# A change to a kernel

A Trainium2 kernel in Tile for eight cores. Each change is traced through the code before it is run; then its result is given, and at the end why.

## The inputs

From the reference program:

~~~python
D_MODEL = 1024
BATCH = 1
SEQ = 256
DEPTH = 1
A_HEAD_DIM = 64
A_HEADS = D_MODEL // A_HEAD_DIM
A_GROUP_SIZE = 4
A_KV_HEADS = A_HEADS // A_GROUP_SIZE
A_WIDTH = A_HEADS * A_HEAD_DIM
A_KV_WIDTH = A_KV_HEADS * A_HEAD_DIM
CMP_BLOCK = 32
CMP_STRIDE = 16
SEL_BLOCK = 64
N_SELECT = 16
WINDOW = 512
Q_BLOCK = 128
FORCE_SCORE = 1.0e4
POOL_WINDOWS = (2, 4, 8, 16)
B_WIDTH = D_MODEL
POOL_GROUP = B_WIDTH // len(POOL_WINDOWS)
HG_EXPAND = 128
C_WIDTH = D_MODEL
HG_HEADS = C_WIDTH // HG_EXPAND
HG_VDIM = C_WIDTH // HG_HEADS
HG_CHUNK = 64
N_BRANCH = 3
BRANCH_WIDTH = D_MODEL
NORM_EPS = 1e-6
SPLIT_SIZES = (
    A_WIDTH,
    A_KV_WIDTH, A_KV_WIDTH,
    A_KV_WIDTH, A_KV_WIDTH,
    A_KV_WIDTH, A_KV_WIDTH,
    3 * A_HEADS,
    A_WIDTH,
    B_WIDTH, B_WIDTH,
    C_WIDTH, C_WIDTH, C_WIDTH, C_WIDTH,
    N_BRANCH * D_MODEL,
)
SPLIT_POINTS = tuple(int(v) for v in np.cumsum(SPLIT_SIZES)[:-1])
N_IN = int(sum(SPLIT_SIZES))
_drawn_inputs = setup_float32
def setup_float32(seed: int = 0) -> dict:
    key = jax.random.key(0)
    ks = jax.random.split(key, 14)
    def nrm(k, shape, s):
        return jax.random.normal(k, shape, jnp.float32) * s
    return {
        'x': nrm(ks[0], (BATCH, SEQ, D_MODEL), 1.0),
        'pre_norm': 1.0 + nrm(ks[1], (DEPTH, D_MODEL), 0.05),
        'w_in': nrm(ks[2], (DEPTH, D_MODEL, N_IN), D_MODEL ** -0.5),
        'cmp_pe_k': nrm(ks[3], (DEPTH, CMP_BLOCK, A_HEAD_DIM), 0.1),
        'cmp_pe_v': nrm(ks[4], (DEPTH, CMP_BLOCK, A_HEAD_DIM), 0.1),
        'cmp_w_k': nrm(ks[5], (DEPTH, CMP_BLOCK, A_HEAD_DIM, A_HEAD_DIM), (CMP_BLOCK * A_HEAD_DIM) ** -0.5),
        'cmp_w_v': nrm(ks[6], (DEPTH, CMP_BLOCK, A_HEAD_DIM, A_HEAD_DIM), (CMP_BLOCK * A_HEAD_DIM) ** -0.5),
        'pool_w': nrm(ks[7], (DEPTH, len(POOL_WINDOWS), POOL_GROUP, POOL_GROUP), POOL_GROUP ** -0.5),
        'pool_scale': 1.0 + nrm(ks[8], (DEPTH, B_WIDTH), 0.1),
        'hgrn_lb_logits': nrm(ks[9], (DEPTH, C_WIDTH), 1.0),
        'hgrn_norm': 1.0 + nrm(ks[10], (DEPTH, C_WIDTH), 0.05),
        'w_branch': nrm(ks[11], (DEPTH, N_BRANCH, BRANCH_WIDTH, D_MODEL), BRANCH_WIDTH ** -0.5),
        'w_out': nrm(ks[12], (DEPTH, D_MODEL, D_MODEL), D_MODEL ** -0.5),
        'post_norm': 1.0 + nrm(ks[13], (DEPTH, D_MODEL), 0.05),
    }
def setup_float32(seed=0):
    import zlib
    import numpy as np
    out = dict(_drawn_inputs(seed))
    spreads = {}
    factors = {}
    for name, (base, spread) in spreads.items():
        noise = np.random.default_rng([zlib.crc32(name.encode()), seed]).standard_normal(out[name].shape)
        drawn = base * np.exp(spread * noise) if base else spread * noise
        out[name] = __import__('jax').numpy.asarray(drawn.astype(out[name].dtype))
    for name, factor in factors.items():
        out[name] = (out[name] * factor).astype(out[name].dtype)
    return out
def setup_inputs():
    return {k: jnp.asarray(v).astype(jnp.bfloat16) for k, v in setup_float32(0).items()}
~~~

## The kernel

This version passes the check below.

~~~python
from contextlib import ExitStack
import numpy as np
import ml_dtypes
from concourse import mybir
import concourse.bass as bass
BF = mybir.dt.bfloat16
F32 = mybir.dt.float32
ET = mybir.EngineType
AF = mybir.ActivationFunctionType
OP = mybir.AluOpType
AX = mybir.AxisListType
NEG = -1.0e30
GROUP = [list(range(8))]
bf = ml_dtypes.bfloat16
COL_Q, COL_KV, COL_GATE, COL_SA = 0, 1024, 2560, 2608
COL_BV, COL_BS, COL_CQ, COL_CF, COL_CI, COL_CS, COL_MG = 3632, 4656, 5680, 6704, 7728, 8752, 9776
LEVELS = [64, 32, 16, 8, 4, 2, 1]
def input_shard_spec():
    return {"w_branch": (None, None, None, ("core_a", "core_b", "hbm"))}
def _pool_consts():
    s = np.arange(256)[:, None]
    t = np.arange(256)[None, :]
    own, prev = np.zeros((4, 2, 128, 128)), np.zeros((4, 2, 16, 128))
    for g, w in enumerate((2, 4, 8, 16)):
        m = ((s <= t) & (s > t - w)) / np.minimum(t + 1, w) - (s == t)
        for a in range(2):
            own[g, a] = m[a * 128:(a + 1) * 128, a * 128:(a + 1) * 128]
        prev[g, 1] = m[112:128, 128:256]
    return own.reshape(1024, 128).astype(bf), prev.reshape(128, 128).astype(bf)
def _level_masks():
    s = np.arange(128)[:, None]
    t = np.arange(128)[None, :]
    secs = [(s > t)]
    for h in LEVELS:
        b = 2 * h
        same = (s // b) == (t // b)
        right = (t % b) >= h
        m = same & np.where(right, ((s % b) >= h) & (s <= t), ((s % b) < h) & (s > t))
        secs.append(m)
    secs.append(s <= t)
    e = np.concatenate(secs, axis=1)
    am = []
    for h in LEVELS:
        b = 2 * h
        tr = np.array([x for x in range(128) if x % b >= h])[None, :]
        am.append(((s // b) == (tr // b)) & ((s % b) < h))
    return np.concatenate([e] + am, axis=1).astype(np.float32).astype(bf)
def kernel(tc, ins, outs):
    nc = tc.nc
    V, S, G, T, Y = nc.vector, nc.scalar, nc.gpsimd, nc.tensor, nc.sync
    st = ExitStack()
    with st:
        st.enter_context(nc.allow_low_precision("bf16 operands"))
        st.enter_context(nc.allow_non_contiguous_dma("small strided loads"))
        P1 = st.enter_context(tc.sbuf_pool(name="sb", bufs=1))
        PS = [st.enter_context(tc.psum_pool(name=f"ps{i}", bufs=4)) for i in range(2)]
        turn_of = [0]
        def ps(dt=F32, k=None):
            if k is None:
                k = turn_of[0] = 1 - turn_of[0]
            return PS[k].tile([128, 512 if dt == F32 else 1024], dt, name="ps", tag="ps")
        def sb(shape, dt, name):
            return P1.tile(shape, dt, name=name)
        c_id = nc.inline_tensor(np.eye(128).astype(bf), name="c_id")
        c_pl, c_pp = (nc.inline_tensor(c, name=n) for c, n in zip(_pool_consts(), ("c_pl", "c_pp")))
        c_lv = nc.inline_tensor(_level_masks(), name="c_lv")
        x = sb([128, 2, 1024], BF, "x")
        xv = ins["x"][0].rearrange("(a p) d -> p a d", p=128)
        wv = ins["w_in"][0].rearrange("(k p) n -> p k n", p=128)
        ident = sb([128, 128], BF, "ident")
        xg = sb([128, 2, 1024], BF, "xg")
        hT = sb([128, 8, 256], BF, "hT")
        grow = hT[0:32, 0:4, :].rearrange("p a b -> p (a b)")
        sm1 = sb([128, 128], BF, "sm1")
        G.memset(sm1[:], 0.0)
        pgain = sb([128, 128], BF, "pgain")
        ac = sb([128, 192], BF, "ac")
        wkk, wcc = sb([128, 8, 128], BF, "wkk"), sb([128, 8, 128], BF, "wcc")
        wvg = sb([128, 8, 140], BF, "wvg")
        wq, wsa = sb([128, 8, 256], BF, "wq"), sb([128, 8, 256], BF, "wsa")
        wcf, wcq, wci, wcs = (sb([128, 8, 256], BF, n) for n in ("wcf", "wcq", "wci", "wcs"))
        wbv, wbs, pw = ([sb([128, k, 256], BF, f"{n}{a}") for a in range(2)] for n, k in (("wbv", 8), ("wbs", 8), ("pw", 2)))
        pg, pp = ([sb([128, 128], BF, f"{n}{a}") for a in range(2)] for n in ("pg", "pp"))
        cw = {n: sb([128, 17, 64], BF, "cw" + n) for n in "kv"}
        for n in "kv":
            G.memset(cw[n][:, 16, :], 0.0)
        lv = sb([128, 1152], BF, "lv")
        lw = sb([128, 448], BF, "lw")
        wmg = sb([128, 3, 8, 128], BF, "wmg")
        wb = sb([128, 3, 8, 128], BF, "wb")
        wo = sb([128, 8, 128], BF, "wo")
        pad = sb([128, 64], BF, "pad")
        psb = sb([128, 2], BF, "psb")
        def w_in(out, col, n):
            return lambda: Y.dma_start(out=out, in_=wv[:, :, col:col + n])
        def plain(out, in_):
            return lambda: Y.dma_start(out=out, in_=in_)
        def branch(n):
            src = ins["w_branch"][0, n]
            if n == 2:
                return plain(wb[:, 2], src.rearrange("(j p) d -> p j d", p=128))
            return plain(wb[:, n].rearrange("p (g c) d -> p g (c d)", c=2), src.rearrange("(g p c) d -> p g (c d)", p=128, c=2))
        st.enter_context(tc.manual_schedule(engines={ET.SP}))
        for arm in tc.SwitchCoreId([ET.SP], n=256):
            rank = arm.logical % 8
            g = rank // 2
            loads = [
                plain(x[:, 0], xv[:, 0]),
                plain(grow, ins["pre_norm"][0:1, :].broadcast_to([32, 1024])),
                plain(x[:, 1], xv[:, 1]),
            ]
            a = rank % 2
            small_b = [
                w_in(wbv[a][:], COL_BV + g * 256, 256),
                plain(pw[a][:], ins["pool_w"][0, g].rearrange("(k p) d -> p k d", p=128)),
                plain(pg[a][:], c_pl[g * 256 + a * 128:g * 256 + (a + 1) * 128, :]),
                plain(pp[a][0:16, :], c_pp[g * 32 + a * 16:g * 32 + (a + 1) * 16, :]),
            ]
            gate_b = w_in(wbs[a][:], COL_BS + g * 256, 256)
            scale_b = plain(psb[:], ins["pool_scale"][0, g * 256:(g + 1) * 256].rearrange("(p c) -> p c", c=2))
            if a == 0:
                mine = [
                    w_in(wkk[:, :, 0:64], COL_KV + 2 * 256 + g * 64, 64),
                    w_in(wkk[:, :, 64:128], COL_KV + 4 * 256 + g * 64, 64),
                    w_in(wq[:], COL_Q + g * 256, 256),
                    plain(sm1[0:16, :], ins["cmp_pe_k"][0].rearrange("(j q) d -> j (q d)", q=2)),
                    plain(sm1[64:80, :], ins["cmp_pe_v"][0].rearrange("(j q) d -> j (q d)", q=2)),
                    plain(sm1[80:96, 64:128], ins["cmp_pe_v"][0].rearrange("(j q) d -> j q d", q=2)[:, 0, :]),
                    w_in(wcc[:, :, 0:64], COL_KV + g * 64, 64),
                    w_in(wcc[:, :, 64:128], COL_KV + 256 + g * 64, 64),
                    plain(cw["k"][:, 0:16], ins["cmp_w_k"][0].rearrange("(j q) d e -> (q d) j e", q=2)),
                    scale_b,
                    plain(pad[0:2, :], c_id[0:2, 0:64]),
                    small_b[0],
                    w_in(wvg[:, :, 0:64], COL_KV + 3 * 256 + g * 64, 64),
                    w_in(wvg[:, :, 64:128], COL_KV + 5 * 256 + g * 64, 64),
                    w_in(wvg[:, :, 128:140], COL_GATE + g * 12, 12),
                    plain(cw["v"][:, 0:16], ins["cmp_w_v"][0].rearrange("(j q) d e -> (q d) j e", q=2)),
                    w_in(wsa[:], COL_SA + g * 256, 256),
                    *small_b[1:],
                    gate_b,
                ]
            else:
                mine = [
                    w_in(wcf[:], COL_CF + g * 256, 256),
                    plain(sm1[96:98, :], ins["hgrn_norm"][0].rearrange("(a p) -> a p", p=128)[2 * g:2 * g + 2, :]),
                    scale_b,
                    plain(lv[:], c_lv[:, 0:1152]),
                    w_in(wcq[:], COL_CQ + g * 256, 256),
                    plain(lw[:], c_lv[:, 1152:1600]),
                    w_in(wci[:], COL_CI + g * 256, 256),
                    *small_b,
                    w_in(wcs[:], COL_CS + g * 256, 256),
                    gate_b,
                ]
            mine += [plain(pad[2 * i:2 * i + 2, :], c_id[0:2, 0:64]) for i in range(20 - len(mine))]
            loads += mine
            loads += [w_in(wmg[:, n], COL_MG + n * 1024 + rank * 128, 128) for n in range(3)]
            loads += [branch(0), branch(2), branch(1)]
            for f in loads:
                f()
        mhalf = sb([128, 256], F32, "mhalf")
        wz = sb([128, 512], BF, "wz")
        def rsqrt(out, in_, scale, eps, eng=G):
            eng.tensor_scalar(out, in_, scale, eps, OP.mult, OP.add)
            G.tensor_tensor(out, out, mhalf[:, 0:out.shape[-1]], OP.pow)
        ss = sb([128, 2], F32, "ss")
        junk = sb([128, 2, 1024], BF, "junk")
        rs = sb([128, 2], F32, "rs")
        dg = sb([128, 2, 128], BF, "dg")
        cols = sb([128, 128], BF, "cols")
        gb = sb([128, 512], BF, "gb")
        ALL = {ET.Activation, ET.PE, ET.DVE, ET.Pool}
        st.enter_context(tc.manual_schedule(engines=ALL))
        V.memset(wz[:], 0.0)
        one = sb([32, 128], BF, "one")
        V.memset(one[:], 1.0 / 32)
        G.memset(mhalf[:], -0.5)
        eps = sb([128, 1], F32, "eps")
        G.memset(eps[:], 1e-6)
        G.memset(ident[:], 0.0)
        G.affine_select(out=ident[:], in_=ident[:], compare_op=OP.not_equal, fill=1.0, base=0, pattern=[[-1, 128]], channel_multiplier=1)
        G.memset(ac[:], 0.0)
        G.affine_select(out=ac[:, 0:128], in_=ac[:, 0:128], compare_op=OP.is_ge, fill=NEG, base=0, pattern=[[-1, 128]], channel_multiplier=1)
        G.affine_select(out=ac[:, 128:192], in_=ac[:, 128:192], compare_op=OP.is_ge, fill=NEG, base=-31, pattern=[[128, 2], [-16, 32]], channel_multiplier=1)
        tick, tock = sb([128, 32], F32, "tick"), sb([128, 32], F32, "tock")
        def level(n, i0=0, eng=G.tensor_copy):
            for i in range(i0, i0 + n):
                V.memset(tick[:, i:i + 1], 0.0)
                eng(tock[:, i:i + 1], tick[:, i:i + 1])
        def role_x(table):
            S.preload_act_table_set(table)
            p = ps()
            gbs = []
            for i in range(9):
                n = 400 if i == 5 else 512
                T.matmul(p[:, 0:n], wz[:, 0:128], wz[:, 0:n], start=True, stop=True)
                if i == 5:
                    for j in range(2):
                        gbs.append(ps())
                        T.matmul(gbs[j][:], one[:], grow[:, j * 512:(j + 1) * 512], start=True, stop=True)
            for a in range(2):
                S.activation(junk[:, a], x[:, a], AF.Square, accum_out=ss[:, a:a + 1])
                rsqrt(rs[:, a:a + 1], ss[:, a:a + 1], 1.0 / 1024, 1e-6)
            def gain(a, j, g):
                c = slice(j * 512, (j + 1) * 512)
                V.tensor_tensor(xg[:, a, c], x[:, a, c], g, OP.mult)
            def diag(a):
                V.tensor_scalar(dg[:, a], ident[:], rs[:, a:a + 1], None, OP.mult)
            gain(0, 0, gbs[0][:])
            gain(0, 1, gbs[1][:])
            S.copy(gb[:], gbs[1][:])
            diag(0)
            gain(1, 0, gbs[0][:])
            diag(1)
            gain(1, 1, gb[:])
            parts = {}
            for a in range(2):
                for i in range(2):
                    p = parts[a, i] = ps()
                    for k in range(4):
                        T.matmul(p[:, k * 128:(k + 1) * 128], xg[:, a, (4 * i + k) * 128:(4 * i + k + 1) * 128], dg[:, a], start=True, stop=True)
            for a in range(2):
                for i, copy in enumerate((V.tensor_copy if a else S.copy, S.copy)):
                    copy(hT[:, 4 * i:4 * i + 4, a * 128:(a + 1) * 128], parts[a, i][:].rearrange("p (k t) -> p k t", k=4))
        o_ac = [sb([128, 2, 128], BF, f"o_ac{a}") for a in range(2)]
        o_b = sb([128, 2, 128], BF, "o_b")
        sg = sb([128, 3, 256], F32, "sg")
        def projT(out, w):
            for k in range(8):
                T.matmul(out, w(k), hT[:, k, :], start=(k == 0), stop=(k == 7))
        def projM(out, w, a):
            for k in range(8):
                T.matmul(out, hT[:, k, a * 128:(a + 1) * 128], w(k), start=(k == 0), stop=(k == 7))
        def small_cols():
            p = ps(BF)
            T.transpose(p[:, 0:128], sm1[:], ident[:])
            V.tensor_copy(cols[:], p[:, 0:128])
        def silu_z(w, z):
            for c in range(2):
                projT(z[:, c * 256:(c + 1) * 256], lambda k: w[:, k, c * 128:(c + 1) * 128])
        def silu_gate(w, name, z=None, n=256):
            if z is None:
                z = ps()
                silu_z(w, z)
            t = sb([128, 2 * n], F32, name + "_t")
            S.activation(t[:], z[:, 0:2 * n], AF.Tanh, scale=0.5)
            g = sb([128, 2, n], F32, name)
            V.scalar_tensor_tensor(g[:].rearrange("p a b -> p (a b)"), t[:], 1.0, z[:, 0:2 * n], OP.add, OP.mult)
            return g
        mz = {}
        def merge_p(n, part):
            if part == 0:
                mz[n] = ps()
            for k in range(4 * part, 4 * part + 4):
                T.matmul(mz[n][:, 0:256], wmg[:, n, k, :], hT[:, k, :], start=(k == 0), stop=(k == 7))
            if part == 1:
                S.activation(sg[:, n, :], mz[n][:, 0:256], AF.Tanh, scale=0.5)
        def merge_gate(n):
            merge_p(n, 0)
            merge_p(n, 1)
        class PoolB:
            def __init__(self, a):
                self.a, self.t0 = a, 112 * a
                self.n = 128 + 16 * a
                self.vT = sb([128, 2, self.n], BF, f"b_vT{a}")
                self.m = sb([128, 256], BF, f"b_m{a}")
                self.mp = sb([128, 256], BF, f"b_mp{a}")
                self.psc = sb([128, 2], F32, f"b_psc{a}")
            def v_p(self, c):
                if c == 0:
                    self.pv = ps(k=0)
                for k in range(8):
                    T.matmul(self.pv[:, c * self.n:(c + 1) * self.n], wbv[self.a][:, k, c * 128:(c + 1) * 128],
                             hT[:, k, self.t0:256 - 128 * (1 - self.a)], start=(k == 0), stop=(k == 7))
            def v_c(self, copy):
                copy(self.vT[:].rearrange("p c t -> p (c t)"), self.pv[:, 0:2 * self.n])
            def v(self, copy):
                self.v_p(0)
                self.v_p(1)
                self.v_c(copy)
            def mix(self, copy):
                p = ps()
                for c in range(2):
                    T.matmul(p[:, 0:256], self.vT[:, c, self.n - 128:self.n], pw[self.a][:, c, :], start=(c == 0), stop=(c == 1))
                copy(self.m[:], p[:, 0:256])
                if self.a:
                    p = ps()
                    for c in range(2):
                        T.matmul(p[0:16, 0:256], self.vT[:, c, 0:16], pw[self.a][:, c, :], start=(c == 0), stop=(c == 1))
                    copy(self.mp[0:16, :], p[0:16, 0:256])
            def scale(self):
                V.tensor_scalar(self.psc[:], psb[:], 0.5, None, OP.mult)
            def z_p(self, c):
                if c == 0:
                    self.zb = ps()
                for k in range(8):
                    T.matmul(self.zb[:, c * 128:(c + 1) * 128], wbs[self.a][:, k, c::2],
                             hT[:, k, self.a * 128:(self.a + 1) * 128], start=(k == 0), stop=(k == 7))
            def z(self):
                self.z_p(0)
                self.z_p(1)
            def gate(self):
                self.g = silu_gate(None, f"gb{self.a}", self.zb, 128)
            def pool_p(self):
                self.pp = p = ps()
                for c in range(2):
                    o = p[:, c * 128:(c + 1) * 128]
                    T.matmul(o, self.m[:, c::2], pg[self.a][:], start=True, stop=not self.a)
                    if self.a:
                        T.matmul(o, self.mp[0:16, c::2], pp[self.a][0:16, :], start=False, stop=True)
            def pool(self):
                p = self.pp
                for c in range(2):
                    V.scalar_tensor_tensor(o_b[:, c, :], p[:, c * 128:(c + 1) * 128], self.psc[:, c:c + 1], self.g[:, c, :], OP.mult, OP.mult)
        def role_a():
            m_q = ac[:, 0:128]
            m_c = ac[:, 128:192].rearrange("p (t c) -> p t c", t=2)
            kz = sb([128, 2, 2, 256], BF, "kz")
            G.memset(kz[:], 0.0)
            ckp = sb([128, 2, 4, 32], BF, "ckp")
            G.memset(ckp[:], 0.0)
            xk = sb([128, 16, 16], BF, "xk")
            G.memset(xk[:], 0.0)
            xvv = sb([128, 19, 32], BF, "xvv")
            G.memset(xvv[:], 0.0)
            vaug = sb([128, 2, 2, 65], BF, "vaug")
            G.memset(vaug[:], 1.0)
            cvb = sb([128, 4, 65], BF, "cvb")
            G.memset(cvb[:], 0.0)
            for h in range(4):
                G.memset(cvb[h * 32:(h + 1) * 32, h, 64:65], 1.0)
            p = ps()
            for a in range(2):
                t = slice(a * 128, (a + 1) * 128)
                for k in range(8):
                    T.matmul(p[:, t], wkk[:, k, :], hT[:, k, t], start=(k == 0), stop=(k == 7))
            for i in range(2):
                V.tensor_copy(kz[0:64, i, 0, :], p[i * 64:(i + 1) * 64, 0:256])
                S.copy(kz[64:128, i, 1, :], p[i * 64:(i + 1) * 64, 0:256])
            qT = sb([128, 2, 256], BF, "qT")
            for c in range(2):
                p = ps()
                projT(p[:, 0:256], lambda k: wq[:, k, c * 128:(c + 1) * 128])
                (V.tensor_copy, S.copy)[c](qT[:, c, :], p[:, 0:256])
            small_cols()
            mall = [sb([128, 2, 4], F32, f"mall{a}") for a in range(2)]
            rmp = {}
            def row_max_s(a, i, cs=(0, 1)):
                if a == 0:
                    p = ps(k=1)
                    pv = p[:].rearrange("p (h k) -> p h k", h=4)
                for c in cs:
                    if a == 0:
                        rmp[a, i, c] = p
                        T.matmul(pv[:, 2 * c:2 * c + 2], qT[:, c, 0:128], kz[:, i, :, 0:128], start=True, stop=False)
                        T.matmul(pv[:, 2 * c:2 * c + 2], ident[:], m_q.unsqueeze(1).broadcast_to([128, 2, 128]), start=False, stop=True)
                    else:
                        rmp[a, i, c] = p = ps(k=1)
                        pv = p[:].rearrange("p (h k) -> p h k", h=2)
                        T.matmul(pv, qT[:, c, 128:256], kz[:, i], start=True, stop=False)
                        T.matmul(pv[:, :, 128:256], ident[:], m_q.unsqueeze(1).broadcast_to([128, 2, 128]), start=False, stop=True)
            nb = [sb([128, 2, 4], F32, f"nb{a}") for a in range(2)]
            pq = [sb([128, 2, 4, 128 * (a + 1)], BF, f"pq{a}") for a in range(2)]
            pT = [sb([128, a + 1, 2, 4, 128], BF, f"pT{a}") for a in range(2)]
            def row_max_r(a, i):
                for c in range(2):
                    if a == 1:
                        V.tensor_reduce(mall[1][:, i, 2 * c:2 * c + 2], rmp[a, i, c][:].rearrange("p (h k) -> p h k", h=2), AX.X, OP.max)
                    elif c == 0:
                        V.tensor_reduce(mall[0][:, i, :], rmp[a, i, c][:].rearrange("p (h k) -> p h k", h=4), AX.X, OP.max)
                V.tensor_scalar(nb[a][:, i, :], mall[a][:, i, :], -0.125, None, OP.mult)
            def probs(a, i):
                for h in range(4):
                    pv = rmp[a, i, h // 2][:].rearrange("p (h k) -> p h k", h=(2, 4)[a == 0])
                    S.activation(pq[a][:, i, h, :], pv[:, h % 2 if a else h, :], AF.Exp, scale=0.125, bias=nb[a][:, i, h:h + 1])
            def turn(a, i, engs):
                p = ps(BF)
                for kt in range(a + 1):
                    for h in range(4):
                        T.transpose(p[:, (kt * 4 + h) * 128:(kt * 4 + h + 1) * 128], pq[a][:, i, h, kt * 128:(kt + 1) * 128], ident[:])
                for kt in range(a + 1):
                    engs[kt](pT[a][:, kt, i], p[:, kt * 512:(kt + 1) * 512].rearrange("p (h q) -> p h q", h=4))
            B = PoolB(0)
            pz = ps(k=0)
            def proj_z(k0, k1):
                for k in range(k0, k1):
                    T.matmul(pz[:, 0:256], wcc[:, k, :], hT[:, k, :], start=(k == 0), stop=(k == 7))
            proj_z(0, 2)
            row_max_s(0, 0)
            row_max_s(0, 1)
            row_max_s(1, 0)
            row_max_r(0, 0)
            row_max_r(0, 1)
            probs(0, 0)
            probs(0, 1)
            colk = [cols[0:64, 0:16], cols[64:128, 0:16]]
            colv = [cols[64:128, 80:96], cols[64:128, 64:80]]
            proj_z(2, 8)
            zv = sb([128, 256], BF, "zv")
            S.copy(zv[64:128, :], pz[64:128, 0:256])
            def blocks(eng, src, i, dst, pe):
                for q in range(2):
                    v = src[i * 64:(i + 1) * 64, q:q + 1]
                    v = bass.AP(tensor=v.tensor, offset=v.offset, ap=[v.ap[0], [2, 16], [16, 15]])
                    r = slice(q * 64, (q + 1) * 64)
                    eng.tensor_tensor(dst[r, 0:16, 0:15], v, pe[q].unsqueeze(2).broadcast_to([64, 16, 15]), OP.add)
            row_max_r(1, 0)
            B.scale()
            row_max_s(1, 1, (0,))
            pk = ps(k=0)
            blocks(V, pz, 0, xk, colk)
            blocks(G, zv, 1, xvv, colv)
            pvv = ps(k=0)
            B.v_p(0)
            row_max_s(1, 1, (1,))
            row_max_r(1, 1)
            probs(1, 0)
            B.v_p(1)
            turn(0, 0, [V.tensor_copy])
            turn(0, 1, [V.tensor_copy])
            for j in range(16):
                T.matmul(pk[:, 0:16], cw["k"][:, j:j + 2, :].rearrange("p a b -> p (a b)"), xk[:, j, :], start=(j == 0), stop=(j == 15))
            for h in range(4):
                b = (h % 2) * 64
                S.copy(ckp[b:b + 64, h // 2, h, 0:15], pk[0:64, 0:15])
            probs(1, 1)
            pv1 = ps(k=0)
            for a in range(2):
                projM(pv1[:, a * 140:(a + 1) * 140], lambda k: wvg[:, k, :], a)
            pvg = pv1[:, 0:280].rearrange("p (a n) -> p a n", a=2)
            S.copy(vaug[:, :, :, 0:64], pvg[:, :, 0:128].rearrange("p a (n d) -> p a n d", n=2))
            tg = sb([128, 2, 12], F32, "tg")
            S.activation(tg[:], pvg[:, :, 128:140], AF.Tanh, scale=0.5)
            tg1 = sb([128, 2, 12], F32, "tg1")
            G.tensor_scalar(tg1[:], tg[:], 1.0, 0.25, OP.add, OP.mult)
            tgv = tg1[:].rearrange("p a (h y) -> p a y h", y=3)
            p = ps()
            for a in range(2):
                pv = p[:, a * 128:(a + 1) * 128]
                for c in range(2):
                    T.matmul(pv, qT[:, c, a * 128:(a + 1) * 128], ckp[:, c].rearrange("p h c -> p (h c)"), start=(c == 0), stop=False)
                T.matmul(pv.rearrange("p (h c) -> p h c", h=4), ident[:], m_c[:, a].unsqueeze(1).broadcast_to([128, 4, 32]), start=False, stop=True)
            mc = sb([128, 8], F32, "mc")
            pv = p[:, 0:256].rearrange("p (g c) -> p g c", c=32)
            V.tensor_reduce(mc[:], pv, AX.X, OP.max)
            V.tensor_scalar(mc[:], mc[:], -1.0e29, None, OP.max)
            sc = sb([128, 8, 32], F32, "sc")
            V.tensor_tensor(sc[:], pv, mc[:].unsqueeze(2).broadcast_to([128, 8, 32]), OP.subtract)
            for j in range(16):
                T.matmul(pvv[:, 0:64], xvv[:, j:j + 4, :].rearrange("p a b -> p (a b)"), cw["v"][:, j, :], start=(j == 0), stop=(j == 15))
            turn(1, 0, [V.tensor_copy, V.tensor_copy])
            for h in range(4):
                S.copy(cvb[h * 32:(h + 1) * 32, h, 0:64], pvv[0:32, 0:64])
            pqc = sb([128, 256], BF, "pqc")
            S.activation(pqc[:], sc[:].rearrange("p g c -> p (g c)"), AF.Exp, scale=0.125)
            ga = sb([128, 2, 256], F32, "ga")
            zg = {}
            def proj_g(c, k0, k1):
                if k0 == 0:
                    zg[c] = ps()
                for k in range(k0, k1):
                    T.matmul(zg[c][:, 0:256], wsa[:, k, c::2], hT[:, k, :], start=(k == 0), stop=(k == 7))
            def gate_a(c):
                z = zg[c]
                t = sb([128, 256], F32, f"ga_t{c}")
                S.activation(t[:], z[:, 0:256], AF.Tanh, scale=0.5)
                return lambda: V.scalar_tensor_tensor(ga[:, c, :], t[:], 1.0, z[:, 0:256], OP.add, OP.mult)
            proj_g(0, 0, 2)
            B.v_c(S.copy)
            turn(1, 1, [V.tensor_copy, V.tensor_copy])
            p = ps(BF)
            for a in range(2):
                T.transpose(p[:, a * 128:(a + 1) * 128], pqc[:, a * 128:(a + 1) * 128], ident[:])
            pTc = sb([128, 256], BF, "pTc")
            S.copy(pTc[:], p[:, 0:256])
            proj_g(0, 2, 8)
            g0 = gate_a(0)
            B.mix(S.copy)
            ows, pvs, mts = {}, {}, {}
            def mix_p(a):
                for c in range(2):
                    p = ps()
                    pv = p[:, 0:390].rearrange("p (y h d) -> p y h d", y=3, h=2)
                    pvs[a, c] = pv
                    T.matmul(pv[:, 0], pTc[:, a * 128:(a + 1) * 128], cvb[:, 2 * c:2 * c + 2, :], start=True, stop=True)
                    for i in range(2):
                        for hp in range(2):
                            for kt in range(a + 1):
                                T.matmul(pv[:, 1 + i, hp], pT[a][:, kt, i, 2 * c + hp, :], vaug[:, kt, i, :], start=(kt == 0), stop=(kt == a))
            dens = {}
            def mix_d(a):
                den = dens[a] = sb([128, 2, 3, 2], F32, f"den{a}")
                for c in range(2):
                    V.tensor_scalar(den[:, c], pvs[a, c][:, :, :, 64], 1.0e-30, None, OP.max)
                V.reciprocal(den[:], den[:])
                V.tensor_tensor(den[:], den[:], tgv[:, a].rearrange("p y (c h) -> p c y h", c=2), OP.mult)
            def mix_w(a):
                ow = ows[a] = sb([128, 3, 256], BF, f"ow{a}")
                V.tensor_tensor(
                    ow[:, :, 0:128].rearrange("p y (h d) -> p y h d", h=2), pvs[a, 0][:, :, :, 0:64],
                    dens[a][:, 0].unsqueeze(3).broadcast_to([128, 3, 2, 64]), OP.mult)
                mix_s(a, 0)
            def mix_s(a, h):
                for y in range(3):
                    S.activation(ows[a][:, y, 128 + h * 64:192 + h * 64], pvs[a, 1][:, y, h, 0:64], AF.Copy, scale=dens[a][:, 1, y, h:h + 1])
            def mix_v(a):
                V.tensor_tensor(
                    ows[a][:, :, 192:256], pvs[a, 1][:, :, 1, 0:64],
                    dens[a][:, 1, :, 1:2].broadcast_to([128, 3, 64]), OP.mult)
            pos = {}
            def mix_t(a):
                po = pos[a] = ps()
                for c in range(2):
                    for y in range(3):
                        T.matmul(po[:, c * 128:(c + 1) * 128], ows[a][:, y, c::2], ident[:], start=(y == 0), stop=(y == 2))
            def mix_o(a):
                V.tensor_tensor(o_ac[a][:], pos[a][:, 0:256].rearrange("p (c t) -> p c t", c=2), ga[:, :, a * 128:(a + 1) * 128], OP.mult)
            mix_p(0)
            proj_g(1, 0, 8)
            mix_d(0)
            mix_w(0)
            g1 = gate_a(1)
            g0()
            mix_v(0)
            mix_p(1)
            B.z_p(0)
            g1()
            mix_t(0)
            mix_o(0)
            level(3)
            B.z_p(1)
            mix_d(1)
            B.gate()
            B.pool_p()
            mix_w(1)
            B.pool()
            mix_s(1, 1)
            merge_gate(0)
            merge_gate(1)
            mix_t(1)
            mix_o(1)
            merge_gate(2)
        def role_c():
            ones = sb([128, 128], BF, "ones")
            G.memset(ones[:], 1.0)
            B = PoolB(1)
            G.memset(pad[:], 0.0)
            lf = sb([128, 2, 256], BF, "lf")
            kk = sb([128, 2, 256], BF, "kk")
            kT = sb([128, 2, 256], BF, "ckT")
            t1 = sb([128, 2, 256], F32, "t1")
            sp = sb([128, 2, 256], F32, "sp")
            e = sb([128, 2, 2, 8, 128], BF, "e")
            zs = []
            for a in range(2):
                z = ps()
                projM(z[:, 0:256], lambda k: wcf[:, k, :], a)
                S.activation(t1[:, a], z[:, 0:256], AF.Abs)
                S.activation(t1[:, a], t1[:, a], AF.Exp, scale=-1.0)
                S.activation(t1[:, a], t1[:, a], AF.Ln, bias=1.0)
                V.scalar_tensor_tensor(lf[:, a], z[:, 0:256], 0.0, t1[:, a], OP.min, OP.subtract)
                V.scalar_tensor_tensor(sp[:, a], z[:, 0:256], 0.0, t1[:, a], OP.max, OP.add)
            qT = sb([128, 2, 256], BF, "cqT")
            vv = sb([128, 2, 256], BF, "cv")
            def proj_q(c):
                p = ps()
                projT(p[:, 0:256], lambda k: wcq[:, k, c * 128:(c + 1) * 128])
                V.tensor_copy(qT[:, c, :], p[:, 0:256])
            def proj_v(a, copy=V.tensor_copy):
                p = ps()
                projM(p[:, 0:256], lambda k: wci[:, k, :], a)
                copy(vv[:, a, :], p[:, 0:256])
            def decay(a):
                for h in range(2):
                    for i in range(2):
                        p = ps()
                        T.matmul(p[:], lf[:, a, h * 128:(h + 1) * 128], lv[:, a * 128 + i * 512:a * 128 + (i + 1) * 512], start=True, stop=True)
                        S.activation(e[:, h, a, 4 * i:4 * i + 4, :].rearrange("p l t -> p (l t)"), p[:], AF.Exp)
            def keys(a, copy=V.tensor_copy):
                p = ps(BF)
                for h in range(2):
                    T.transpose(p[:, h * 128:(h + 1) * 128], kk[:, a, h * 128:(h + 1) * 128], ident[:])
                copy(kT[:, :, a * 128:(a + 1) * 128], p[:, 0:256].rearrange("p (h t) -> p h t", h=2))
            hn = sb([128, 2], F32, "hn")
            kt = sb([128, 2, 2, 8, 128], BF, "kt")
            qt = sb([128, 2, 2, 8, 128], BF, "qt")
            am = sb([128, 2, 2, 448], BF, "am")
            ad = sb([128, 2, 3, 128], BF, "ad")
            on = sb([128, 2, 2, 128], F32, "on")
            def decayed(b, h, engs=(V, V)):
                kb = kT[:, h, b * 128:(b + 1) * 128].unsqueeze(1)
                qb = qT[:, h, b * 128:(b + 1) * 128].unsqueeze(1)
                nk, nq = (slice(0, 8), slice(1, 8)) if b == 0 else (slice(0, 7), slice(0, 8))
                engs[0].tensor_tensor(kt[:, h, b, nk], e[:, h, b, nk], kb.broadcast_to([128, nk.stop - nk.start, 128]), OP.mult)
                engs[1].tensor_tensor(qt[:, h, b, nq], e[:, h, b, nq], qb.broadcast_to([128, nq.stop - nq.start, 128]), OP.mult)
            def attend(b, h):
                p = ps()
                for l, n in enumerate(LEVELS):
                    sec = l + 1 - b
                    rhs = qt[:, h, b, sec, :].rearrange("p (n two m) -> p n two m", two=2, m=n)[:, :, 1, :]
                    T.matmul(p[:, l * 64:(l + 1) * 64].rearrange("p (n m) -> p n m", m=n), kt[:, h, b, sec, :], rhs, start=True, stop=True)
                V.tensor_tensor(am[:, h, b, :], p[:, 0:448], lw[:], OP.mult)
                pd = ps()
                T.matmul(pd[:, 0:128], kT[:, h, b * 128:(b + 1) * 128], qT[:, h, b * 128:(b + 1) * 128], start=True, stop=True)
                if b == 1:
                    T.matmul(pd[:, 128:256], kt[:, h, 0, 0, :], qt[:, h, 1, 7, :], start=True, stop=True)
                    S.copy(ad[:, h, 2, :], pd[:, 128:256])
                V.tensor_tensor(ad[:, h, b, :], pd[:, 0:128], ident[:], OP.mult)
            pos = {}
            def values(b, h):
                po = ps()
                pos[b, h] = po
                o = po[:, 0:128]
                vb = vv[:, b, h * 128:(h + 1) * 128]
                T.matmul(o, vb, ad[:, h, b, :], start=True, stop=False)
                if b == 1:
                    T.matmul(o, vv[:, 0, h * 128:(h + 1) * 128], ad[:, h, 2, :], start=False, stop=False)
                for l, n in enumerate(LEVELS):
                    ov = o.rearrange("p (n two m) -> p n two m", two=2, m=n)[:, :, 1, :]
                    T.matmul(ov, vb, am[:, h, b, l * 64:(l + 1) * 64].rearrange("p (n m) -> p n m", m=n), start=False, stop=(l == 6))
                sq = sb([128, 128], BF, f"sq{h}{b}")
                S.activation(sq[:], o, AF.Square)
                return sq
            def gated(b, h):
                V.scalar_tensor_tensor(on[:, b, h, :], pos[b, h][:, 0:128], hn[:, h:h + 1], gcc[:, h, b * 128:(b + 1) * 128], OP.mult, OP.mult)
            rt = sb([128, 2, 2], F32, "rt")
            dr = sb([128, 2, 2, 128], BF, "dr")
            def norm_s(b, sqs):
                pn = ps()
                for h in range(2):
                    T.matmul(pn[:, h:h + 1], sqs[h][:], ones[:, 0:1], start=True, stop=True)
                rsqrt(rt[:, b], pn[:, 0:2], 1.0, 128e-6, V)
            def norm_d(b):
                for h in range(2):
                    V.tensor_scalar(dr[:, b, h], ident[:], rt[:, b, h:h + 1], None, OP.mult)
            pns = {}
            def norm_t(b):
                pn = ps()
                T.matmul(pn[:, 0:256], ones[:], dr[:, b].rearrange("p h t -> p (h t)"), start=True, stop=True)
                pns[b] = pn
            def norm_o(b):
                V.tensor_tensor(o_ac[b][:], on[:, b], pns[b][:, 0:256].rearrange("p (h t) -> p h t", h=2), OP.mult)
            proj_q(0)
            decay(0)
            proj_q(1)
            for a in range(2):
                S.activation(kk[:, a], sp[:, a], AF.Exp, scale=-1.0)
            proj_v(0)
            keys(0)
            decayed(0, 0)
            decayed(0, 1)
            decay(1)
            proj_v(1, S.copy)
            keys(1, S.copy)
            S.preload_act_table_set("exp_and_others")
            small_cols()
            V.tensor_scalar(hn[:], cols[:, 96:98], 0.5 * 128 ** 0.5, None, OP.mult)
            attend(0, 0)
            B.v_p(0)
            attend(0, 1)
            decayed(1, 0)
            decayed(1, 1, (G, V))
            B.v_p(1)
            B.v_c(S.copy)
            B.scale()
            zc = ps()
            silu_z(wcs, zc)
            gcc_t = sb([128, 512], F32, "gc_t")
            S.activation(gcc_t[:], zc[:], AF.Tanh, scale=0.5)
            gcc = sb([128, 2, 256], F32, "gc")
            V.scalar_tensor_tensor(gcc[:].rearrange("p a b -> p (a b)"), gcc_t[:], 1.0, zc[:], OP.add, OP.mult)
            s0 = [values(0, h) for h in range(2)]
            attend(1, 0)
            norm_s(0, s0)
            attend(1, 1)
            gated(0, 0)
            gated(0, 1)
            B.mix(S.copy)
            B.z_p(0)
            norm_d(0)
            B.z_p(1)
            B.gate()
            s1 = [values(1, 0)]
            norm_t(0)
            s1.append(values(1, 1))
            norm_o(0)
            level(12, 0, S.copy)
            B.pool_p()
            norm_s(1, s1)
            gated(1, 0)
            gated(1, 1)
            merge_p(2, 0)
            B.pool()
            merge_p(2, 1)
            merge_p(1, 0)
            norm_d(1)
            norm_t(1)
            norm_o(1)
            merge_p(1, 1)
            merge_gate(0)
        ev_b = sb([128, 8, 256], BF, "ev_b")
        ev = [sb([128, 8, 256], BF, f"ev{a}") for a in range(2)]
        em = [sb([128, 8, 128], BF, f"em{a}") for a in range(2)]
        eo = [sb([128, 8, 130], BF, f"eo{a}") for a in range(2)]
        cc = st.enter_context(tc.collective(replica_groups=GROUP, shared_outs=[ev_b[:], *(t[:] for t in (*ev, *em, *eo))], sems=7))
        for arm in tc.SwitchCoreId([ET.PE, ET.DVE, ET.Activation, ET.Pool], n=128, alike=(2, 4, 8, 16, 32, 64)):
            if arm.logical % 2 == 0:
                role_x("exp_and_others")
                role_a()
            else:
                role_x("natural_log_exp_and_others")
                role_c()
        pg2 = sb([128, 128], BF, "pg2")
        acc = sb([128, 3, 256], F32, "acc")
        mg = [sb([128, 128], BF, f"mg{a}") for a in range(2)]
        ob = [sb([128, 130], BF, f"ob{a}") for a in range(2)]
        pss = sb([128, 2], F32, "pss")
        fs = sb([128, 2], F32, "fs")
        ov = outs[0][0].rearrange("(a p) d -> p a d", p=128)
        def y(n, rhs, a0, a1):
            p = ps()
            for j in range(8):
                T.matmul(p[:, a0:a1], wb[:, n, j, :], rhs(j), start=(j == 0), stop=(j == 7))
            V.scalar_tensor_tensor(acc[:, n, a0:a1], sg[:, n, a0:a1], 1.0, p[:, a0:a1], OP.add, OP.mult)
        def gather(i, dst, src):
            n = cc.remote_dma_broadcast_einops(dst, src, remote_sem=cc.sems[i], repeat="R p f -> S p R f")
            cc.wait_inc(cc.sems[i], n, acquire=[dst])
        def y_ac(n, a):
            y(n, lambda j: ev[a][:, 2 * (j // 2) + n // 2, (j % 2) * 128:(j % 2 + 1) * 128], a * 128, (a + 1) * 128)
        def y_b(a):
            y(1, lambda j: ev_b[:, 2 * (j // 2) + a, (j % 2) * 128:(j % 2 + 1) * 128], a * 128, (a + 1) * 128)
        def add(a, out, n, m):
            t = slice(a * 128, (a + 1) * 128)
            V.tensor_tensor(out, acc[:, n, t], acc[:, m, t], OP.add)
        def out(a):
            po = ps()
            for j in range(8):
                T.matmul(po[:, 0:128], em[a][:, j, :], wo[:, j, :], start=(j == 0), stop=(j == 7))
            S.activation(junk[:, a, 0:128], po[:, 0:128], AF.Square, accum_out=pss[:, a:a + 1])
            V.tensor_copy(ob[a][:, 128:129], pss[:, a:a + 1])
            V.tensor_tensor(ob[a][:, 0:128], po[:, 0:128], pg2[:], OP.mult)
            V.tensor_tensor(ob[a][:, 129:130], pss[:, a:a + 1], ob[a][:, 128:129], OP.subtract)
            gather(5 + a, eo[a][:], ob[a][:])
        fin = [sb([128, 1024], BF, f"fin{a}") for a in range(2)]
        def final_r(a):
            V.tensor_reduce(fs[:, a:a + 1], eo[a][:, :, 128:130], AX.XY, OP.add)
        def final_s(a):
            S.activation(fs[:, a:a + 1], fs[:, a:a + 1], AF.Ln, scale=0.25 / 1024, bias=eps[:])
            S.activation(fs[:, a:a + 1], fs[:, a:a + 1], AF.Exp, scale=-0.5)
        def half(a, h):
            c = slice(h * 512, (h + 1) * 512)
            return fin[a][:, c], eo[a][:, 4 * h:4 * h + 4, 0:128], x[:, a, c], ov[:, a, c]
        def final_n(a, h, eng):
            o, i = half(a, h)[:2]
            o = o.rearrange("p (r e) -> p r e", r=4)
            if eng is S:
                S.activation(o, i, AF.Copy, scale=fs[:, a:a + 1])
            else:
                V.tensor_scalar(o, i, fs[:, a:a + 1], None, OP.mult)
        def final_x(a, h):
            o, _, xx, d = half(a, h)
            V.tensor_tensor(o, o, xx, OP.add)
            Y.dma_start(out=d, in_=o)
        gather(1, ev[0][:], o_ac[0][:].rearrange("p a b -> p (a b)"))
        gather(0, ev_b[:], o_b[:].rearrange("p a b -> p (a b)"))
        gather(2, ev[1][:], o_ac[1][:].rearrange("p a b -> p (a b)"))
        G.memset(wo[:, 0, 0:1], 0.0)
        for arm in tc.SwitchCoreId([ET.SP], n=256):
            rank = arm.logical % 8
            cs = slice(rank * 128, (rank + 1) * 128)
            Y.dma_start(out=wo[:], in_=ins["w_out"][0].rearrange("(j p) d -> p j d", p=128)[:, :, cs])
            Y.dma_start(out=pgain[:], in_=ins["post_norm"][0:1, cs].broadcast_to([128, 128]))
        S.preload_act_table_set("natural_log_exp_and_others")
        S.activation(pg2[:], pgain[:], AF.Copy, scale=0.5)
        y_ac(0, 0)
        y_ac(2, 0)
        add(0, acc[:, 0, 0:128], 0, 2)
        y_b(0)
        add(0, mg[0][:], 0, 1)
        gather(3, em[0][:], mg[0][:])
        y_b(1)
        y_ac(0, 1)
        add(1, acc[:, 0, 128:256], 0, 1)
        y_ac(2, 1)
        add(1, mg[1][:], 0, 2)
        gather(4, em[1][:], mg[1][:])
        out(0)
        out(1)
        final_r(0)
        final_s(0)
        final_n(0, 0, V)
        final_n(0, 1, S)
        final_r(1)
        final_s(1)
        final_x(0, 0)
        final_x(0, 1)
        final_n(1, 0, V)
        final_n(1, 1, S)
        final_x(1, 0)
        final_x(1, 1)
~~~

## The check

Each version is built for the chip and then run in the instruction-level simulator with its race detector on. The run must end, and the outputs must be finite and agree with the reference within bounds. A version can fail by a data race, a semaphore race, a deadlock, NaN or inf, wrong values, a read of memory that it has not written, or a refusal by the build. The simulator fills memory that was never written with NaN and refuses most reads of bytes that still belong to an earlier tile. Tile gives a tile its slot at its first write; tiles of one tag take their slots in the order in which the code first writes them, while other ready work may be reordered; a deadlock over slots is found when the kernel is built. The race detector takes semaphore waits and drains, with what follows from them, as order. Queue order serves between TensorE's matmuls and transposes, except in the row-tile case below; on another engine it does not order a compute instruction's write after an earlier compute instruction's read, whatever the distance. It also counts as data races, when nothing orders them, two engines on one PSUM bank and 32-partition quadrant, reads included; two matmuls from different row tiles of one tiling mode into one bank and quadrant; and two Pool instructions in which different Q7 cores both read or both write the same 16 partitions, the cores being counted from each operand's start partition. A wait on an engine's compute instruction covers its earlier compute instructions. Most reads of SBUF or PSUM bytes last written under another tensor's name are refused, padding included.

## Change 1, to the kernel above

~~~diff
--- before.py
+++ after.py
@@ -715,7 +715,6 @@
         acc = sb([128, 3, 256], F32, "acc")
         mg = [sb([128, 128], BF, f"mg{a}") for a in range(2)]
         ob = [sb([128, 130], BF, f"ob{a}") for a in range(2)]
-        pss = sb([128, 2], F32, "pss")
         fs = sb([128, 2], F32, "fs")
         ov = outs[0][0].rearrange("(a p) d -> p a d", p=128)
         def y(n, rhs, a0, a1):
@@ -737,14 +736,12 @@
             po = ps()
             for j in range(8):
                 T.matmul(po[:, 0:128], em[a][:, j, :], wo[:, j, :], start=(j == 0), stop=(j == 7))
-            S.activation(junk[:, a, 0:128], po[:, 0:128], AF.Square, accum_out=pss[:, a:a + 1])
-            V.tensor_copy(ob[a][:, 128:129], pss[:, a:a + 1])
+            S.activation(junk[:, a, 0:128], po[:, 0:128], AF.Square, accum_out=ob[a][:, 128:130].bitcast(F32))
             V.tensor_tensor(ob[a][:, 0:128], po[:, 0:128], pg2[:], OP.mult)
-            V.tensor_tensor(ob[a][:, 129:130], pss[:, a:a + 1], ob[a][:, 128:129], OP.subtract)
             gather(5 + a, eo[a][:], ob[a][:])
         fin = [sb([128, 1024], BF, f"fin{a}") for a in range(2)]
         def final_r(a):
-            V.tensor_reduce(fs[:, a:a + 1], eo[a][:, :, 128:130], AX.XY, OP.add)
+            V.tensor_reduce(fs[:, a:a + 1], eo[a][:, :, 128:130].bitcast(F32), AX.XY, OP.add)
         def final_s(a):
             S.activation(fs[:, a:a + 1], fs[:, a:a + 1], AF.Ln, scale=0.25 / 1024, bias=eps[:])
             S.activation(fs[:, a:a + 1], fs[:, a:a + 1], AF.Exp, scale=-0.5)
~~~

### Trace

1. The hunks.
 - Hunk 1 drops the tile `pss`, fp32 [128, 2].
 - Hunk 2, in `out(a)`: `accum_out` moves from `pss[:, a:a + 1]` to `ob[a][:, 128:130].bitcast(F32)`. The `tensor_copy` (high half) and the `subtract` (low half) go. `ob[a]` stays bf16 [128, 130].
 - Hunk 3, in `final_r(a)`: the reduce reads `eo[a][:, :, 128:130].bitcast(F32)` instead of 16 bf16 numbers.

2. Does any other line use `pss`? Its three reads and one write all stood in `out`, and all are replaced. `rs`, `ss` and `fs` are other tiles, so no name is left undefined.

3. Shape and alignment of the write. A row of `ob[a]` has 130 × 2 = 260 bytes. Element 128 starts at byte 256, and two bf16 are 4 bytes, so the view is [128, 1] fp32 at byte 256, a multiple of 4. The Trainium skill's SBUF page asks for a start at a multiple of the element size, which 256 meets. ScalarE may write SBUF, and `accum_out` stays fp32 as with `pss`.

4. Shape of the read. `eo[a]` rows are 8 × 260 = 2080 bytes. The pair for rank r starts at 260r + 256: 256, 516 and, for r = 7, 2076, all multiples of 4. The step of 130 bf16 becomes 65 fp32. The view is [128, 8, 1], and `AX.XY` reduces it to [128, 1], which fits `fs[:, a:a + 1]`. The last word ends at 2080, inside the row.

5. Are all bytes of `ob[a]` written before the gather? Columns 0 to 127 come from `V.tensor_tensor(ob[a][:, 0:128], po[:, 0:128], pg2[:], OP.mult)`, and 128 to 129 from the accumulator. Together they cover 130, and the view belongs to the same tile. `gather(5 + a, eo[a][:], ob[a][:])` now has producers on ACT and DVE; both are recorded accesses of `ob[a]`, so Tile derives both waits. `cc.wait_inc(..., acquire=[dst])` still stands before `final_r`.

6. Which waits left with the removed lines? The `tensor_copy` read `pss`, so DVE waited there for ACT before reading `po`. Now the `Square` and the `mult` both read one bank of `po` with no data dependency between them. Is that a PSUM collision? Tile orders any same-bank pair from two engines within a tensor, reads included. The kernel already leans on this: `gain(0, 1, gbs[1][:])` on DVE beside `S.copy(gb[:], gbs[1][:])` on ACT. The bank order therefore survives. The two writes into `ob[a]` touch disjoint bytes.

7. Is the number the same? Before, high + low approximated the sum; now the fp32 sum itself travels. `scale=0.25 / 1024` applies to the sum of eight either way. The value is at least as exact.

8. What does the gather move? Its operands are `ob[a][:]` and `eo[a][:]`, both bf16. Columns 128 and 129 are now the low and high halves of an fp32. The high half is a normal bf16 for a positive finite sum. The low half is mantissa bits 0 to 15 read as bf16: its exponent field is bits 7 to 14. When these eight are all ones, the bf16 is NaN, or inf if the seven bits below are zero.

9. How often is that? Each core has 256 rows, so eight cores make 2048 sums of 128 squares, with low bits close to uniform. At 1/256 each, about 8 of the 2048 halves carry such a pattern, and the chance of none is about e^-8. The old code wrote two arithmetic bf16 values, always finite. As bytes, a copy leaves the sum intact, and `final_r` reads fp32, so no output becomes NaN.

10. Does a bf16 NaN pattern inside the transfer count? The check fills unwritten memory with NaN, and one failure is NaN or inf on the way. A transfer examined in its operand dtype, bf16, meets these patterns; one examined only as bytes does not. No printed line settles which, and the Trainium skill does not say.

11. Weighing. Alignment, coverage, bank order and arithmetic all close. The open risk is the bf16 gather of raw fp32 halves, almost sure to carry several NaN patterns with these inputs. If transfers are checked for finiteness, the first failure is NaN at `gather(5, ...)`; otherwise the version would pass. The forecast leans slightly toward the former.

Verdict before the run: it produces NaN or inf (chance of passing: 47 in 100).

### Result

The version produced NaN or inf.

~~~text
concourse.bass_interp.WorkerFailure: Worker process crashed during simulation: 4 (exit code 1), 5 (exit code 1), 6 (exit code 1)
Worker 4 raised bass_rust.NonfiniteError: ob1_8674 has 1 nan elements, 0.006009615384615385%
(The other workers' errors are in this exception's `raised`, and on stderr.)
~~~

## Trying a fix

Steps 8 to 10 found this: worker 4's `ob1_8674` has one NaN in 128 × 130 = 16640 bf16 elements, 0.00601 %, a raw fp32 half. The repair keeps the accumulator's exact word but types tile and transfer as fp32, the source and its destination `eo` both.

~~~diff
--- before.py
+++ after.py
@@ -703,5 +703,5 @@
         ev = [sb([128, 8, 256], BF, f"ev{a}") for a in range(2)]
         em = [sb([128, 8, 128], BF, f"em{a}") for a in range(2)]
-        eo = [sb([128, 8, 130], BF, f"eo{a}") for a in range(2)]
+        eo = [sb([128, 8, 65], F32, f"eo{a}") for a in range(2)]
         cc = st.enter_context(tc.collective(replica_groups=GROUP, shared_outs=[ev_b[:], *(t[:] for t in (*ev, *em, *eo))], sems=7))
         for arm in tc.SwitchCoreId([ET.PE, ET.DVE, ET.Activation, ET.Pool], n=128, alike=(2, 4, 8, 16, 32, 64)):
@@ -715,5 +715,5 @@
         acc = sb([128, 3, 256], F32, "acc")
         mg = [sb([128, 128], BF, f"mg{a}") for a in range(2)]
-        ob = [sb([128, 130], BF, f"ob{a}") for a in range(2)]
+        ob = [sb([128, 65], F32, f"ob{a}") for a in range(2)]
         fs = sb([128, 2], F32, "fs")
         ov = outs[0][0].rearrange("(a p) d -> p a d", p=128)
@@ -737,10 +737,10 @@
             for j in range(8):
                 T.matmul(po[:, 0:128], em[a][:, j, :], wo[:, j, :], start=(j == 0), stop=(j == 7))
-            S.activation(junk[:, a, 0:128], po[:, 0:128], AF.Square, accum_out=ob[a][:, 128:130].bitcast(F32))
-            V.tensor_tensor(ob[a][:, 0:128], po[:, 0:128], pg2[:], OP.mult)
+            S.activation(junk[:, a, 0:128], po[:, 0:128], AF.Square, accum_out=ob[a][:, 64:65])
+            V.tensor_tensor(ob[a][:, 0:64].bitcast(BF), po[:, 0:128], pg2[:], OP.mult)
             gather(5 + a, eo[a][:], ob[a][:])
         fin = [sb([128, 1024], BF, f"fin{a}") for a in range(2)]
         def final_r(a):
-            V.tensor_reduce(fs[:, a:a + 1], eo[a][:, :, 128:130].bitcast(F32), AX.XY, OP.add)
+            V.tensor_reduce(fs[:, a:a + 1], eo[a][:, :, 64:65], AX.XY, OP.add)
         def final_s(a):
             S.activation(fs[:, a:a + 1], fs[:, a:a + 1], AF.Ln, scale=0.25 / 1024, bias=eps[:])
@@ -748,5 +748,5 @@
         def half(a, h):
             c = slice(h * 512, (h + 1) * 512)
-            return fin[a][:, c], eo[a][:, 4 * h:4 * h + 4, 0:128], x[:, a, c], ov[:, a, c]
+            return fin[a][:, c], eo[a][:, 4 * h:4 * h + 4, 0:64].bitcast(BF), x[:, a, c], ov[:, a, c]
         def final_n(a, h, eng):
             o, i = half(a, h)[:2]
~~~

Column 64 is now a real finite fp32 sum. Each other fp32 word holds two bf16 results, and its exponent comes wholly from the upper one, so finite results make a finite word. Rows stay 260 and 2080 bytes, and the gathers copy the same bytes under the same waits. The remaining risks are the narrowing `bitcast(BF)` on slices, strided in `half`, and an fp32 broadcast; both look regular, so passing is likely. Chance of passing: 87 in 100.

The patched version passed the check.

The run confirms that the finiteness check accepts the fp32 tiles and that the narrowing views and the fp32 broadcast build and agree with the reference; no hunk was tested alone. The row still carries the same 260 bytes under the same waits, so the patch quiets the check and repairs no wrong data; the patched version was not run on a chip. It gives up no part of the change: `pss` and the split stay gone. No other printed line sends raw fp32 halves as bf16.

## Why change 1 failed

The rule is that the simulator judges NaN by the dtype in which the bytes are read, which the message's element count bears out. A low half reads as NaN when the word's bits 7 to 14 are all ones and bits 0 to 6 are not all zero, although the fp32 sum is finite. Before the change both columns held bf16 results of arithmetic.

The Trainium skill's DMA page gives memcpy as the default, and a cast only where dtypes differ; here both sides are bf16. On a chip the bytes would arrive unchanged and `final_r` would read the right fp32 sum, so only the checker objects; not run there.

The trace in hindsight. Steps 8 and 9 decided it: the low half as bf16, with about 2048/256 = 8 inf or NaN patterns expected over the eight cores. The message settles the doubt left open in step 10: the pattern is caught in the bf16 dtype. Step 11's forecast was a guess on that point. Step 2 miscounts: `out` reads `pss` twice, in the `tensor_copy` and the `subtract`, not three times; its conclusion that no use is left still holds. Step 11's "the first failure is NaN at `gather(5, ...)`" is not what the printed error shows: worker 4 names the tile whose gather has index 6; workers 5 and 6 are not detailed. Step 9's claim that no output becomes NaN was not run for the failing version, but the patched version moves the same bytes and passed.

To carry over. When raw fp32 bits are packed into a bf16 tile by a bitcast, check the dtype in which each later instruction or transfer reads those bytes: a low half can read as NaN in the simulator though the fp32 value is finite.
